# A change to a kernel

A Trainium2 kernel in raw Bass. Each change is traced through the code before it is run; then its result is given, and at the end why.

## The inputs

From the reference program:

~~~python
D_MODEL = 2048
BATCH = 1
SEQ = 128
DEPTH = 2
DEC_BATCH = 1
DEC_SEQ = 128
PAST_LEN = 128
GRID_W = 64
HEAD_DIM = 64
BLK = 128
A_HEADS = 8
A_KV_HEADS = 2
A_GROUP = A_HEADS // A_KV_HEADS
WIN = 128
DIFF_HEADS = 4
DIFF_V_DIM = 2 * HEAD_DIM
NA_HEADS = 8
NA_ROWS = 8
NA_COLS = 16
F_GROUPS = 4
F_GROUP_W = 128
N_BRANCH = 4
BR_W = A_HEADS * HEAD_DIM
IN_W = A_HEADS * HEAD_DIM + 2 * A_KV_HEADS * HEAD_DIM + 2 * DIFF_HEADS * 2 * HEAD_DIM + DIFF_HEADS * DIFF_V_DIM + 3 * NA_HEADS * HEAD_DIM + F_GROUPS * F_GROUP_W
N_GROUPS = 4
EXP_PER_GROUP = 4
N_EXPERTS = N_GROUPS * EXP_PER_GROUP
TOP_K = 2
D_EXPERT = 256
ROPE_BASE = 10000.0
EPS = 1e-6
NEG = -1e30
kernel_name = 'hybrid_diffusion_prefix_trunk_step'
F32 = jnp.float32
_drawn_inputs = setup_inputs
def setup_inputs(seed: int = 0) -> dict:
    key = jax.random.key(seed)
    ks = iter(jax.random.split(key, 40))
    def nrm(shape, scale=1.0):
        return jax.random.normal(next(ks), shape, F32) * scale
    D = D_MODEL
    return {
        'x_prompt': nrm((BATCH, SEQ, D)),
        'x_sample': nrm((DEC_BATCH, DEC_SEQ, D)),
        'cache_attn_k': nrm((DEC_BATCH, DEPTH, PAST_LEN, A_KV_HEADS, HEAD_DIM)),
        'cache_attn_v': nrm((DEC_BATCH, DEPTH, PAST_LEN, A_KV_HEADS, HEAD_DIM)),
        'cache_diff_k': nrm((DEC_BATCH, DEPTH, PAST_LEN, DIFF_HEADS, 2, HEAD_DIM)),
        'cache_diff_v': nrm((DEC_BATCH, DEPTH, PAST_LEN, DIFF_HEADS, DIFF_V_DIM)),
        'cache_na_k': nrm((DEC_BATCH, DEPTH, PAST_LEN, NA_HEADS, HEAD_DIM)),
        'cache_na_v': nrm((DEC_BATCH, DEPTH, PAST_LEN, NA_HEADS, HEAD_DIM)),
        'c': nrm((DEC_BATCH, D)),
        'c_ctx': nrm((D,)),
        'w_mod': nrm((DEPTH, D, 6 * D), D ** -0.5),
        'b_mod': nrm((DEPTH, 6 * D), 0.01),
        'norm1_g': 1.0 + nrm((DEPTH, D), 0.05),
        'w_in': nrm((DEPTH, D, IN_W), D ** -0.5),
        'attn_sink': nrm((DEPTH, A_HEADS)),
        'diff_lambda': nrm((DEPTH, 4, HEAD_DIM), 0.1),
        'diff_sub_g': 1.0 + nrm((DEPTH, DIFF_V_DIM), 0.05),
        'na_rpb': nrm((DEPTH, NA_HEADS, 2 * NA_ROWS - 1, 2 * NA_COLS - 1), 0.1),
        'w_branch': nrm((DEPTH, N_BRANCH, BR_W, D), BR_W ** -0.5),
        'w_gate': nrm((DEPTH, D, N_BRANCH * D), D ** -0.5),
        'b_gate': nrm((DEPTH, N_BRANCH * D), 0.01),
        'w_out': nrm((DEPTH, D, D), D ** -0.5),
        'norm2_g': 1.0 + nrm((DEPTH, D), 0.05),
        'w_router_group': nrm((DEPTH, D, N_GROUPS), D ** -0.5),
        'b_router_group': nrm((DEPTH, N_GROUPS), 0.01),
        'w_router_expert': nrm((DEPTH, D, N_EXPERTS), D ** -0.5),
        'b_router_expert': nrm((DEPTH, N_EXPERTS), 0.01),
        'w_exp_gate': nrm((DEPTH, N_EXPERTS, D, D_EXPERT), D ** -0.5),
        'w_exp_up': nrm((DEPTH, N_EXPERTS, D, D_EXPERT), D ** -0.5),
        'w_exp_down': nrm((DEPTH, N_EXPERTS, D_EXPERT, D), D_EXPERT ** -0.5),
        'final_g': 1.0 + nrm((D,), 0.05),
    }
def setup_inputs(seed=0):
    import zlib
    import numpy as np
    out = dict(_drawn_inputs(seed))
    spreads = {}
    factors = {'b_gate': 3.48,
     'b_router_group': 3.093,
     'attn_sink': 8.0,
     'na_rpb': 2.879,
     'b_router_expert': 3.01}
    for name, (base, spread) in spreads.items():
        noise = np.random.default_rng([zlib.crc32(name.encode()), seed]).standard_normal(out[name].shape)
        drawn = base * np.exp(spread * noise) if base else spread * noise
        out[name] = __import__('jax').numpy.asarray(drawn.astype(out[name].dtype))
    for name, factor in factors.items():
        out[name] = (out[name] * factor).astype(out[name].dtype)
    return out
~~~

## The kernel

This version passes the check below. Parts that the changes do not touch are left out, as marked.

~~~python
import math
from contextlib import ExitStack
import numpy as np
import concourse.bass as bass
from concourse import mybir
F32 = mybir.dt.float32
F32R = mybir.dt.float32r
U32 = mybir.dt.uint32
I32 = mybir.dt.int32
ALU = mybir.AluOpType
ACT = mybir.ActivationFunctionType
AX = mybir.AxisListType
P = 128
TILES = 2
PROMPT, SAMPLE = 0, 1
COLS = 512
KB = 4
RAW_SLOTS = 4
SPLIT_SLOTS = 2
MOD_SLOTS = 4
HALF = 2
HALVES = KB // HALF
HD = 64
EPS = 1e-6
GRID_W = 64
NA_ROWS, NA_COLS = 8, 16
PAD_W = 128
def need(engine, semaphore, count):
    if not (isinstance(count, int) and count <= 0):
        engine.wait_ge(semaphore, count)
class Cursor:
    def __init__(self):
        self.at = {}
        self.loop = None
        self.first = False
    def next(self, name):
        k = self.at.get(name, 0)
        self.at[name] = k + 1
        if self.loop is None:
            return k
        register, first, start, rates = self.loop
        return (register - first) * rates.get(name, 0) + k
    def done(self, name):
        k = self.next(name)
        self.at[name] -= 1
        return k
    def parity(self, name, slots):
        return self.at.get(name, 0) % slots
    def rounds(self, engine, count, body, left_out=None):
# ... lines 50 to 68 left out
def shape_constants():
# ... lines 70 to 87 left out
    which = np.tile(np.arange(16, dtype=np.float32), (P, 1))
    group = np.tile(np.arange(16, dtype=np.float32) // 4, (P, 1))
    order = np.stack([t, t + P], 1).astype(np.float32)
    earlier = (t[:, None] < t[None, :]).astype(np.float32)
    places_in_order = np.concatenate([np.tile(np.arange(2 * P, dtype=np.float32), (P, 1)), earlier], 1)
# ... lines 93 to 99 left out
def trunk(nc, io, places, sizes):
    D = io["x_prompt"].shape[2]
    DEPTH = io["attn_sink"].shape[0]
    NK = D // P
    NE, DE, IN_W = sizes
    NCH = D // COLS
    MODS = 6 * D // COLS
    UPC = NK // KB
    FIRST = 2 * D // COLS
    def mod_stage(l, stage):
        spans = {"fourier": [(l, MODS - 4, MODS - 3)], "attention": [(l, MODS - 3, MODS)]}
        if l + 1 < DEPTH:
            spans = {"fourier": [(l, MODS - 4, MODS - 2)], "attention": [(l, MODS - 2, MODS), (l + 1, 0, 4)],
                     "norm": [(l + 1, 4, FIRST)]}
        return [(m, c) for m, a, b in spans.get(stage, []) for c in range(a, b)]
    DENSE = FIRST // 2
    IN_MODS, GATE_MODS = FIRST, FIRST + DENSE
    DENSE_IN, DENSE_LAYER = DENSE * UPC, 3 * DENSE * UPC
    IN_STORES = 2
    STORES = IN_STORES + NCH
    STAGES = ("fourier", "attention", "norm", "turn back")
    MOD_ORDER = [(0, c) for c in range(FIRST)] + [m for l in range(DEPTH) for s in STAGES for m in mod_stage(l, s)]
    A_H, B_H, C_H = 8, 4, 8
    AQ, AK, AV, BQ, BK, BV, CQ, CK, CV, FF = 0, 512, 640, 768, 1280, 1792, 2304, 2816, 3328, 3840
    IN_CHUNKS = IN_W // COLS
    IN_REST = IN_W - IN_CHUNKS * COLS
    GROUP_N = 4
    PER = NE // GROUP_N
    DOWN = GROUP_N * NCH
    LAYER_CHUNKS = IN_CHUNKS + 1 + (2 * 4 + NCH) * NCH + NE + DOWN
    SORT_UNITS = (0, 0, 1, 1, 1, 1, 1, 3)
    EARLY = range(3, 3 + SPLIT_SLOTS * HALVES)
    W_OUT_SLOTS = {"unit": NCH} | {f"{n}{i}": NCH // RAW_SLOTS for n in ("in", "split") for i in range(RAW_SLOTS)}
    LAM = [0.8 - 0.6 * math.exp(-0.3 * l) for l in range(DEPTH)]
    with ExitStack() as ctx:
        spot = [(nc.sbuf_base + 31) // 32 * 32]
        def place(name, shape, dtype=F32, at=None):
            size = 4 * int(np.prod(shape[1:]))
            where = spot[0] if at is None else at
            t = nc.alloc_sbuf_tensor_at(name, shape, dtype, offset=where)
            if at is None:
                spot[0] += (size + 31) // 32 * 32
            return t
# ... lines 143 to 235 left out
        def constant(name):
            a, n = places[name]
            return const[:, a:a + n]
        ident, mirror, mask = constant("ident"), constant("mirror"), constant("mask")
        fourier = constant("fourier")
        banks = [ctx.enter_context(nc.psum_tensor(f"bank{i}", [P, 512], F32)) for i in range(8)]
# ... lines 242 to 245 left out
        def sem(name):
            return ctx.enter_context(nc.semaphore(name))
# ... lines 248 to 283 left out
        back_turned, back_copied = sem("back_turned"), sem("back_copied")
        sort_summed, slots_high, slots_low = sem("sort_summed"), sem("slots_high"), sem("slots_low")
        slots_kept = sem("slots_kept")
        windows_ready, window_high, window_low = sem("windows_ready"), sem("window_high"), sem("window_low")
        out_sorted_high, out_back, added = sem("out_sorted_high"), sem("out_back"), sem("added")
        def jobs():
            return [(b, t) for b in "ABC" for t in (SAMPLE, PROMPT)]
        def q_blocks(b):
            return 4
        def k_blocks(b):
            return 1 if b == "A" else 4
        def n_blocks(b, t):
            return q_blocks(b) + k_blocks(b) * (2 if t == SAMPLE else 1)
        def heads(b, g):
            if b == "A":
                return [(2 * g + r // 2, 0, r % 2, 2 * g + r // 2 + 4 * (r % 2)) for r in range(4)]
            if b == "B":
                return [(2 * g + r // 2, 2 * g + r // 2, r % 2, 2 * g + r // 2) for r in range(4)]
            return [(2 * g + r // 2, 2 * g + r // 2, r % 2, 4 * g + r) for r in range(4)]
        GROUPS = [(j, b, t, g) for j, (b, t) in enumerate(jobs()) for g in range(2)]
        NG = len(GROUPS)
        TURNS = [(n_blocks(b, t) + 3) // 4 for b, t in jobs()]
        def keys(t):
            return 2 if t == SAMPLE else 1
        def score_row(g, r, t):
            return banks[2 * (g % 2) + r % 2], r // 2 * P * keys(t)
        def value_cols(b, head):
            return (head // 4 * HD, HD) if b == "A" else ((head * P, P) if b == "B" else (head * HD, HD))
        V_AT = {"A": AV, "B": BV, "C": CV}
        BRANCH = {"A": 0, "B": 1, "C": 2, "F": 3}
        def unit(name, i):
            return io[name][bass.ds(i, 1)].rearrange("a p (k n) -> p (a k) n", k=KB)
        def mod_place(l, c, j, slot):
            early = j < HALF and any((l, c) == mod_stage(n, "fourier")[0] for n in range(DEPTH))
            return in_mod_w[:, j, :, :] if early else mod_w[:, slot, :, :]
        rows_dram = nc.dram_tensor("modulation_rows", [DEPTH, 2, TILES * D], F32, kind="Internal").ap()
# ... lines 320 to 323 left out
            def load(src, width=COLS):
                slot = at.parity("unit", RAW_SLOTS)
                at.next("unit")
                need(sp, low_ready[slot], at.next(f"in{slot}") * HALVES)
                sp.dma_start(raw_w[:, slot, :, 0:width], src).then_inc(raw_in[slot], 16)
            def load_mod(l, c, places=range(UPC)):
                for j in places:
                    slot = at.parity("mod_unit", MOD_SLOTS)
                    need(sp, mod_used, at.next("mod_unit") - MOD_SLOTS + 1)
                    sp.dma_start(mod_place(l, c, j, slot), unit("w_mod", (c + l * MODS) * UPC + j)).then_inc(mod_in[slot], 16)
            def load_dense(slots, c, j):
                slot = at.parity("dense", 2)
                need(sp, dense_used, at.next("dense") - 1)
                sp.dma_start(slots[slot], unit("w_mod", c * UPC + j)).then_inc(dense_in[slot], 16)
            def load_mods(chunks, behind=UPC):
                need(sp, unit_used, (at.done("unit") - behind) * HALVES if chunks else 0)
                for l, c in chunks:
                    load_mod(l, c)
# ... lines 342 to 358 left out
                def vectors():
                    sp.dma_start(sub_g[:, l:l + 1], io["diff_sub_g"][l].rearrange("(p a) -> p a", a=1)).then_inc(vectors_in, 16)
                    sp.dma_start(sinks[:, l, :], io["attn_sink"][l:l + 1, :].broadcast_to([P, A_H])).then_inc(vectors_in, 16)
                    sp.dma_start(router_b[:, l, 0:4], io["b_router_group"][l:l + 1, :].broadcast_to([P, 4])).then_inc(vectors_in, 16)
                    sp.dma_start(router_b[:, l, 4:20], io["b_router_expert"][l:l + 1, :].broadcast_to([P, 16])).then_inc(vectors_in, 16)
                def caches():
                    sp.dma_start(cache_a[:, 0, :], io["cache_attn_k"][0, l].rearrange("s h d -> s (h d)")).then_inc(cache_a_in, 16)
                    sp.dma_start(cache_a[:, 1, :], io["cache_attn_v"][0, l].rearrange("s h d -> s (h d)")).then_inc(cache_a_in, 16)
                    sp.dma_start(cache_bc[:, 0, :], io["cache_diff_k"][0, l].rearrange("s h m d -> s (h m d)")).then_inc(cache_bc_in, 16)
                    sp.dma_start(cache_bc[:, 1, :], io["cache_diff_v"][0, l].rearrange("s h d -> s (h d)")).then_inc(cache_bc_in, 16)
                    sp.dma_start(lam_in[:, :, :], io["diff_lambda"][l:l + 1].broadcast_to([P, 4, HD])).then_inc(lam_in_s, 16)
# ... lines 370 to 392 left out
                def mod_unit(d, i):
                    load_dense([in_mod_w[:, z, :, :] for z in range(2)], l * MODS + IN_MODS + d, i)
# ... lines 395 to 441 left out
                def load_rows(row, which):
                    sp.dma_start(row[:, :, :].rearrange("p t n -> p (t n)"),
                                 rows_dram[l, which:which + 1, :].broadcast_to([P, TILES * D])).then_inc(rows_in, 16)
                def gate_mod(n, e):
                    load_dense([z[:, :, :] for z in gate_mod_w], l * MODS + GATE_MODS + NCH * (e // UPC) + n, e % UPC)
                def w_out(quarter):
                    for m in range(NCH):
                        load(unit("w_out", (m + l * NCH) * UPC + quarter))
                at.rounds(sp, NCH, gates, W_OUT_SLOTS)
                w_out(NCH - 1)
                def merge():
                    sp.wait_ge(dense_used, DENSE_LAYER * (l + 1))
                    sp.dma_start(router_raw[:, :, 0:4], io["w_router_group"][l].rearrange("(k p) n -> p k n", p=P)).then_inc(router_in, 16)
                    sp.dma_start(router_raw[:, :, 4:20], io["w_router_expert"][l].rearrange("(k p) n -> p k n", p=P)).then_inc(router_in, 16)
                    sp.wait_ge(dense_stored, STORES * (l + 1))
                    load_rows(gate_row, 1)
                merge()
                def routing():
                    sp.dma_start(numbers[:, :], io["numbers"]).then_inc(numbers_in, 16)
                    load_mods(mod_stage(l, "norm") + mod_stage(l, "turn back"))
# ... lines 462 to 471 left out
                def down(n):
                    for j in range(NE * DE // P // KB):
                        load(unit("w_exp_down", (n + l * NCH) * (NE * DE // P // KB) + j))
# ... lines 475 to 485 left out
        def _(act):
# ... lines 487 to 496 left out
            def pass_unit():
                slot = at.parity("unit", RAW_SLOTS)
                at.next("unit")
                at.next(f"in{slot}")
            def split_ahead():
                slot, part, u = at.parity("unit", RAW_SLOTS), at.parity("unit", SPLIT_SLOTS), at.done("unit")
                act.wait_ge(raw_in[slot], at.done(f"in{slot}") * 16 + 16)
                for h in range(HALVES):
                    act.wait_ge(unit_used, (u - SPLIT_SLOTS) * HALVES + h + 1)
                    ks = slice(h * HALF, (h + 1) * HALF)
                    act.activation(high_w[:, part, ks, :], raw_w[:, slot, ks, :], ACT.Copy).then_inc(high_ready, 1)
            def split_early(half):
                if half == 0:
                    act.wait_ge(raw_in[at.parity("unit", RAW_SLOTS)], at.done(f"in{at.parity('unit', RAW_SLOTS)}") * 16 + 16)
                slot, part, u = at.parity("unit", RAW_SLOTS), at.parity("unit", SPLIT_SLOTS), at.done("unit")
                act.wait_ge(unit_used, (u - SPLIT_SLOTS) * HALVES + half + 1)
                ks = slice(half * HALF, (half + 1) * HALF)
                act.activation(high_w[:, part, ks, :], raw_w[:, slot, ks, :], ACT.Copy).then_inc(high_ready, 1)
                if half == HALVES - 1:
                    at.next("unit")
                    at.next(f"in{slot}")
            def mods_done():
                act.wait_ge(mod_used, mods_done.units)
            mods_done.units = UPC * FIRST
            def tile_squares(part, t, dst):
                cols = slice((part + 1) * COLS if part else 0, (part + 2) * COLS)
                act.activation(dst[:, t, cols], x[:, t, cols], ACT.Square, accum_out=parts_sq[:, t, part:part + 1]).then_inc(squares, 1)
            def sum_squares(part):
                for t in range(TILES):
                    tile_squares(part, t, square)
# ... lines 527 to 549 left out
            for l in range(DEPTH):
# ... lines 551 to 602 left out
                def out_copy(first, step, t, source, scale=1.0):
                    n = at.next("out")
                    dst = br_high[:, first:first + step * (source.shape[1] - 1) + 1:step, t, :]
                    act.activation(dst, source, ACT.Copy, scale=scale).then_inc(out_high, 1)
# ... lines 607 to 685 left out
                def gate_pair(b):
                    return (l * LAYER_CHUNKS + IN_CHUNKS + 1 + 2 * b) % 2
                def sigmoids(b, after, done_s, width=COLS):
                    act.wait_ge(unit_used, (at.done("unit") - after) * HALVES)
                    need(act, chunk_read, at.done("chunk") - 1)
                    for t in range(TILES):
                        done = act.activation(sig[:, t, 0:width], banks[2 * b + t][:, 0:width], ACT.Sigmoid)
                    done.then_inc(done_s, 1)
                def copy_rows():
                    act.wait_ge(rows_turned, l + 1)
                    act.activation(row_t[:, :], turn_banks[0][0:2 * TILES * NK, 0:P], ACT.Copy).then_inc(rows_copied, 1)
                    act.wait_ge(rows_copied, l + 1)
                    act.dma_start(rows_dram[l].rearrange("a (q n) -> (a q) n", n=P), row_t[:, :]).then_inc(rows_out, 16)
# ... lines 699 to 717 left out
                        at.next("chunk")
                        if b == 1 and not at.first:
                            w_out_splits()
                def merged_copies():
                    for t in range(TILES):
                        act.wait_ge(merged_turned, at.next("merged") + 1)
                        act.activation(merged_t_high[:, :, t, :], turn_banks[t][:, :].rearrange("p (k n) -> p k n", n=P), ACT.Copy).then_inc(merged_high, 1)
                def w_out_splits():
                    for m in range(NCH):
                        split_high()
                        at.next("chunk")
                at.rounds(act, NCH, gates, W_OUT_SLOTS | {"chunk": NCH, "merged": TILES})
                split_high()
                split_high()
                merged_copies()
                split_high()
                split_high()
                at.at["chunk"] += NCH
                for part in range(3):
                    act.wait_ge(chunk_read, at.done("chunk") - 2 + part)
                    sum_squares(part)
                act.wait_ge(root_ready, 2 * l + 2)
                for g in (2, 3):
                    cols = slice(g * COLS, (g + 1) * COLS)
                    act.activation(normed[:, SAMPLE, cols], x[:, SAMPLE, cols], ACT.Copy, scale=rstd[:, SAMPLE:SAMPLE + 1]).then_inc(act_normed, 1)
                for g in range(KB):
                    act.wait_ge(norm_turned, 2 * KB * l + 2 * g + 2)
                    for k in range(KB):
                        kk = g * KB + k
                        done = act.activation(by_token_t[:, kk, SAMPLE, :], norm_banks[(2 * g + 1) % 4][:, k * P:(k + 1) * P], ACT.Identity,
                                              bias=mod[:, l, 48 + kk, SAMPLE:SAMPLE + 1], scale=scale_t[:, kk, SAMPLE:SAMPLE + 1])
                    done.then_inc(act_full, 1)
                def copy_back(i):
                    act.wait_ge(back_turned, at.next("back_turned") + 1)
                    act.activation(by_token[:, i % 2, i // 2 * COLS:(i // 2 + 1) * COLS], token_banks[i][:, :], ACT.Copy).then_inc(back_copied, 1)
                for i in range(2 * KB):
                    copy_back(i)
                act.wait_ge(route_top, 2 * l + 1)
                for t in range(TILES):
                    done = act.activation(route[:, t, 64:68], route[:, t, 0:4], ACT.Exp, bias=route[:, t, 41:42],
                                          accum_out=route[:, t, 42:43])
                done.then_inc(route_exp, 1)
                act.wait_ge(route_top, 2 * l + 2)
                act.activation(route[:, :, 43:44], route[:, :, 43:44], ACT.Exp).then_inc(route_exp, 1)
                mods_done.units += UPC * len(mod_stage(l, "norm") + mod_stage(l, "turn back"))
                for q in range(NK // 2):
                    act.wait_ge(sort_summed, NK // 2 * l + q + 1)
                    src = banks[2 + q % 2][:, :].rearrange("p (k n) -> p k n", k=2)
                    act.activation(win_high[:, 2 * q:2 * q + 2, :], src[:, :, 0:P], ACT.Copy).then_inc(slots_high, 1)
                    act.activation(by_slot[:, 2 * q:2 * q + 2, :], src, ACT.Copy).then_inc(slots_kept, 1)
                    if mod_stage(l, "norm"):
                        continue
                    if q == EARLY[0]:
                        mods_done()
                    if q in EARLY:
                        split_early((q - EARLY[0]) % HALVES)
                if mod_stage(l, "norm"):
                    mods_done()
                    for q in EARLY:
                        split_early((q - EARLY[0]) % HALVES)
                def unsort_copies():
                    act.wait_ge(unsort_turned, l + 1)
                    for h in range(2):
                        act.activation(unsort[:, 2 * h:2 * h + 2, :, :].rearrange("p g t n -> p (g t n)"), turn_banks[h][:, :], ACT.Copy).then_inc(unsort_ready, 1)
                    act.activation(unsort_rest[:, :, :].rearrange("p t n -> p (t n)"), mod_bank[:, 0:TILES * P], ACT.Copy).then_inc(unsort_ready, 1)
                def gate_values(pair, after):
                    act.wait_ge(unit_used, (at.done("unit") - after) * HALVES)
                    need(act, chunk_read, at.done("chunk") - 1)
                    for t in range(TILES):
                        done = act.activation(sig[:, t, 0:DE], banks[2 * pair + t][:, 0:DE], ACT.Silu)
                    done.then_inc(gate_ready, 1)
                def hid_copy(e):
                    act.wait_ge(hid_turned, at.next("hid") + 1)
                    act.activation(hid_high[:, :, :, :].rearrange("p k t n -> p (k t n)")[:, bass.ds(e * 512, 512)],
                                   turn_banks[hid_copy.bank][:, :], ACT.Copy).then_inc(hid_high_ready, 1)
                def window_piece(j, first):
                    at.next("window")
                    if first is not None:
                        act.wait_ge(unit_used, (at.done("unit") - UPC + 1) * HALVES)
                        ks = slice(j * KB, (j + 1) * KB)
                        act.activation(win_high[:, ks, :], by_slot[:, ks, bass.ds(first, P)], ACT.Copy).then_inc(window_high, 1)
                def experts(g):
                    first = None if at.first else act.value_load(spans[0:1, 0, bass.ds(g * PER, 1)], min_val=0, max_val=P)
                    for h in range(PER):
                        later = h or not at.first
                        for j in range(UPC):
                            if h == 0:
                                window_piece(j, first)
                            if at.first and h == 0 and j < SPLIT_SLOTS:
                                at.next(f"in{at.parity('unit', RAW_SLOTS)}")
                                at.next("unit")
                                continue
                            split_high()
                            if at.first and h == 1 and j == 2:
                                unsort_copies()
                            if j == 1 and later:
                                gate_values((l * LAYER_CHUNKS + LAYER_CHUNKS - DOWN + h + 1) % 2, 2)
                        hid_copy.bank = (h + 1) % 2
                        if later:
                            hid_copy(g * PER + (h - 1))
                        else:
                            at.next("hid")
                        at.next("chunk")
                at.at["unit"] -= SPLIT_SLOTS
                for i in range(SPLIT_SLOTS):
                    at.at[f"in{(at.at['unit'] + i) % RAW_SLOTS}"] -= 1
                for name, n in (("hid", 1), ("window", UPC)):
                    at.at[name] = at.at.get(name, 0) - n
                act.wait_ge(sort_ready, l + 1)
                at.rounds(act, GROUP_N, experts)
                first_pair = (l * LAYER_CHUNKS + LAYER_CHUNKS - DOWN) % 2
                def sorted_out(pair, after):
                    n = at.next("sorted_out")
                    act.wait_ge(unit_used, (at.done("unit") - after) * HALVES)
                    need(act, out_back, n)
                    for t in range(TILES):
                        act.activation(sorted_high[:, t, :], banks[2 * pair + t][:, :], ACT.Copy).then_inc(out_sorted_high, 1)
# ... lines 835 to 867 left out
        def _(dve):
# ... lines 869 to 879 left out
            def split_ahead(*halves):
                slot, part, u = at.parity("unit", RAW_SLOTS), at.parity("unit", SPLIT_SLOTS), at.done("unit")
                for h in halves:
                    dve.wait_ge(high_ready, u * HALVES + h + 1)
                    ks = slice(h * HALF, (h + 1) * HALF)
                    dve.tensor_tensor(low_w[:, part, ks, :], raw_w[:, slot, ks, :], high_w[:, part, ks, :].bitcast(F32),
                                      ALU.subtract).then_inc(low_ready[slot], 1)
            def unit_rows(i):
                dve.drain()
                dve.tensor_copy(unit_cond, cond[:, bass.ds(i * KB, KB), 0:2])
            def dense_wait():
                slot = at.parity("dense", 2)
                at.next("dense")
                dve.wait_ge(dense_in[slot], at.next(f"dense_in{slot}") * 16 + 16)
                return slot
            def dense_product(acc, weights, row, fresh):
                if fresh:
                    return dve.tensor_scalar(acc, weights, row, None, ALU.mult)
                return dve.scalar_tensor_tensor(acc, weights, row, acc, ALU.mult, ALU.add)
            def dense_copy(row, bank):
                dve.wait_ge(dense_rowed, at.next("dense_copy") + 1)
                dve.tensor_copy(row, bank[:, :]).then_inc(dense_copied, 1)
            def dense_store(layer, chunks, bank):
                dve.wait_ge(dense_turned, at.next("dense_store") + 1)
                sums = bank[:, :].rearrange("p (k d w z) -> p d k w z", d=2, w=2, z=32)
                for d, c in enumerate(chunks):
                    own = mod[:, layer, bass.ds(4 * c, 4), :]
                    done = dve.tensor_tensor(own, own, sums[:, d, :, :, 0], ALU.add)
                done.then_inc(dense_stored, 1)
            def split_early(half):
                slot, part, u = at.parity("unit", RAW_SLOTS), at.parity("unit", SPLIT_SLOTS), at.done("unit")
                dve.wait_ge(high_ready, u * HALVES + half + 1)
                ks = slice(half * HALF, (half + 1) * HALF)
                dve.tensor_tensor(low_w[:, part, ks, :], raw_w[:, slot, ks, :], high_w[:, part, ks, :].bitcast(F32),
                                  ALU.subtract).then_inc(low_ready[slot], 1)
                if half == HALVES - 1:
                    at.next("unit")
            def mod_copy():
                m = at.next("mod_copy")
                dve.wait_ge(mod_used, m * UPC + UPC)
                need(dve, mod_turned, m)
                dve.tensor_copy(mod_sums[:, :], mod_bank[:, :]).then_inc(mod_copied, 1)
# ... lines 922 to 929 left out
            def mod_step(units):
                for unit in range(max(units, 1)):
                    if at.done("mod_store") < at.done("mod_copy"):
                        mod_store(*MOD_ORDER[at.done("mod_store")])
                    if units:
                        at.at["mod_unit"] = at.done("mod_unit") + 1
                    if at.done("mod_unit") // UPC > at.done("mod_copy"):
                        mod_copy()
# ... lines 938 to 945 left out
            def scale_quarters(l, g, n):
                ks = slice(g * KB, (g + n) * KB)
                return dve.scalar_tensor_tensor(scale_t[:, ks, :], mod[:, l, NK + g * KB:NK + (g + n) * KB, :], 1.0,
                                                gains[:, 2 * l, ks].unsqueeze(2).broadcast_to([P, n * KB, 2]), ALU.add, ALU.mult)
            def scaled_quarters(quarters=range(KB)):
                for g in quarters:
                    for t in range(TILES):
                        cols = slice(g * COLS, (g + 1) * COLS)
                        dve.tensor_scalar(normed[:, t, cols], x[:, t, cols], rstd[:, t:t + 1], None, ALU.mult).then_inc(quarter_scaled, 1)
            def low_quarter(l, g):
                for t in range(TILES):
                    dve.wait_ge(norm_high, 2 * KB * l + TILES * g + t + 1)
                    dst = slice(g * KB, (g + 1) * KB)
                    dve.tensor_tensor(in_low[:, dst, t, :], full[:, t, :].rearrange("p (k n) -> p k n", n=P),
                                      in_high[:, dst, t, :].bitcast(F32), ALU.subtract).then_inc(norm_low, 1)
# ... lines 961 to 1004 left out
            for l in range(DEPTH):
# ... lines 1006 to 1185 left out
                def proj_pair(b):
                    return (l * LAYER_CHUNKS + IN_CHUNKS + 2 + 2 * b) % 2
# ... lines 1188 to 1198 left out
                def merged_rest():
                    for t in range(TILES):
                        dve.wait_ge(merged_high, at.next("merged") + 1)
                        dve.tensor_tensor(merged_t_low[:, :, t, :], turn_banks[t][:, :].rearrange("p (k n) -> p k n", n=P),
                                          merged_t_high[:, :, t, :].bitcast(F32), ALU.subtract).then_inc(merged_low, 1)
# ... lines 1204 to 1217 left out
                def gate_mod_store(n):
                    dense_store(l, [GATE_MODS + NCH * c + n for c in range(2)], mod_bank)
# ... lines 1220 to 1308 left out
                dve.tensor_tensor(route[:, :, 24:40], route[:, :, 24:40], route[:, :, 48:64], ALU.add)
                dve.drain()
                best(slice(24, 40))
                dve.tensor_tensor(route[:, :, 43:44], picked[:, :, 1:2], picked[:, :, 0:1], ALU.subtract).then_inc(route_top, 1)
                dve.tensor_copy(route[:, :, 44:46], picked_at[:, :, 0:2])
                earlier, rank = ranks[:, 32:59], ranks[:, 64:66]
                same = ranks[:, 72:80].rearrange("p (t g) -> p t g", t=2)
                place_in = ranks[:, 80:88].rearrange("p (t g) -> p t g", t=2)
                count, one_window, first = ranks[:, 96:100], ranks[:, 100:104], ranks[:, 104:108]
                in_window = ranks[:, 112:120].rearrange("p (t g) -> p t g", t=2)
                dve.wait_ge(keys_spread, l + 1)
                dve.tensor_copy(earlier, banks[4][:, 64:91])
                dve.drain()
                ends = earlier[:, 22:27]
                before = earlier[:, 0:18].rearrange("p (t n) -> p t n", t=2)[:, :, 0:4]
                dve.tensor_tensor(place_in, before, ends[:, 0:4].unsqueeze(1).broadcast_to([P, TILES, GROUP_N]), ALU.add)
                dve.tensor_tensor(count, ends[:, 1:5], ends[:, 0:4], ALU.subtract)
                dve.drain()
                dve.tensor_tensor(same, place_in, groups_of[:, :, 0:4], ALU.mult)
                dve.tensor_scalar(one_window, count, float(P), None, ALU.is_le)
                dve.drain()
                dve.tensor_reduce(rank, same, AX.X, ALU.add)
                dve.scalar_tensor_tensor(first, ends[:, 0:4], float(P), one_window, ALU.min, ALU.mult)
                dve.drain()
                dve.wait_ge(numbers_in, 16 * (l + 1))
                for t in range(TILES):
                    dve.tensor_scalar(sort[:, t, :], numbers[:, 0:2 * P], rank[:, t:t + 1], None, ALU.is_equal)
                for i, v in enumerate((first, count)):
                    done = dve.tensor_copy(spans[:, i, :].rearrange("p (g e) -> p g e", g=GROUP_N),
                                           v.unsqueeze(2).broadcast_to([P, GROUP_N, PER]))
                done.then_inc(sort_ready, 1)
                dve.tensor_tensor(in_window, rank.unsqueeze(2).broadcast_to([P, TILES, GROUP_N]),
                                  first.unsqueeze(1).broadcast_to([P, TILES, GROUP_N]), ALU.subtract)
                dve.wait_ge(route_exp, 2 * l + 2)
                dve.tensor_scalar(route[:, :, 46:47], route[:, :, 43:44], 1.0, None, ALU.add)
                dve.tensor_copy(route[:, :, 47:48], route[:, :, 42:43])
                dve.drain()
                dve.reciprocal(route[:, :, 46:48], route[:, :, 46:48])
                dve.drain()
                dve.tensor_tensor(route[:, :, 46:47], route[:, :, 46:47], route[:, :, 47:48], ALU.mult)
                dve.drain()
                dve.tensor_tensor(route[:, :, 47:48], route[:, :, 46:47], route[:, :, 43:44], ALU.mult)
                dve.drain()
                for t in range(TILES):
                    dve.tensor_scalar(comb[:, t, :], constant("which"), route[:, t, 44:45], route[:, t, 46:47], ALU.is_equal, ALU.mult)
                    dve.tensor_scalar(route[:, t, 48:64], constant("which"), route[:, t, 45:46], route[:, t, 47:48], ALU.is_equal, ALU.mult)
                dve.drain()
                dve.tensor_tensor(comb[:, :, :], comb[:, :, :], route[:, :, 48:64], ALU.add).then_inc(comb_ready, 1)
                for t in range(TILES):
                    for g in range(GROUP_N):
                        done = dve.tensor_scalar(sort_windows[:, t, g, :], numbers[:, 0:P], in_window[:, t, g:g + 1], None, ALU.is_equal)
                done.then_inc(windows_ready, 1)
                mod_step(len(mod_stage(l, "norm")) * UPC // 4)
                for q in range(NK // 2):
                    dve.wait_ge(slots_kept, NK // 2 * l + q + 1)
                    src = banks[2 + q % 2][:, :].rearrange("p (k n) -> p k n", k=2)[:, :, 0:P]
                    dve.tensor_tensor(win_low[:, 2 * q:2 * q + 2, :], src, win_high[:, 2 * q:2 * q + 2, :].bitcast(F32), ALU.subtract).then_inc(slots_low, 1)
                    if not mod_stage(l, "norm"):
                        if q in EARLY:
                            split_early((q - EARLY[0]) % HALVES)
                    elif q:
                        mod_step(SORT_UNITS[q])
                if mod_stage(l, "norm"):
                    mod_step(0)
                    for q in EARLY:
                        split_early((q - EARLY[0]) % HALVES)
                def comb_copy():
                    dve.wait_ge(comb_sorted, l + 1)
                    dve.tensor_copy(comb[:, :, :].rearrange("p t e -> p (t e)"), banks[4][:, 0:TILES * NE])
                    dve.drain()
                def hidden(pair, e):
                    n = at.next("hidden")
                    dve.wait_ge(gate_ready, n + 1)
                    need(dve, hid_turned, n)
                    for t in range(TILES):
                        done = dve.scalar_tensor_tensor(prod[:, t, DE:2 * DE], banks[2 * pair + t][:, DE:2 * DE], comb[:, t, bass.ds(e, 1)],
                                                        sig[:, t, 0:DE], ALU.mult, ALU.mult)
                    done.then_inc(chunk_read, 1)
                def hid_rest(e, bank):
                    dve.wait_ge(hid_high_ready, at.next("hid") + 1)
                    cols = bass.ds(e * 512, 512)
                    dve.tensor_tensor(hid_low[:, :, :, :].rearrange("p k t n -> p (k t n)")[:, cols], turn_banks[bank][:, :],
                                      hid_high[:, :, :, :].rearrange("p k t n -> p (k t n)")[:, cols].bitcast(F32),
                                      ALU.subtract).then_inc(hid_stored, 1)
                first_pair = (l * LAYER_CHUNKS + LAYER_CHUNKS - DOWN) % 2
                def window_piece(j, first):
                    n = at.next("window")
                    if first is not None:
                        dve.wait_ge(window_high, n + 1)
                        ks = slice(j * KB, (j + 1) * KB)
                        dve.tensor_tensor(win_low[:, ks, :], by_slot[:, ks, bass.ds(first, P)], win_high[:, ks, :].bitcast(F32),
                                          ALU.subtract).then_inc(window_low, 1)
                def experts(g):
                    first = None if at.first else dve.value_load(spans[0:1, 0, bass.ds(g * PER, 1)], min_val=0, max_val=P)
                    for h in range(PER):
                        later = h or not at.first
                        for j in range(UPC):
                            if h == 0:
                                window_piece(j, first)
                            if at.first and h == 0 and j < SPLIT_SLOTS:
                                at.next("unit")
                            else:
                                split_low()
                            if at.first and h == 1 and j == 1:
                                comb_copy()
                            if j == 1:
                                if later:
                                    hidden((first_pair + h + 1) % 2, g * PER + (h - 1))
                                else:
                                    at.next("hidden")
                        if later:
                            hid_rest(g * PER + (h - 1), (h + 1) % 2)
                        else:
                            at.next("hid")
                for name, n in (("hidden", 1), ("hid", 1), ("window", UPC), ("unit", SPLIT_SLOTS)):
                    at.at[name] = at.at.get(name, 0) - n
                dve.drain()
                at.rounds(dve, GROUP_N, experts)
                def sorted_rest(pair):
                    n = at.next("sorted_rest")
                    need(dve, out_back, n)
# ... lines 1430 to 1433 left out
                def apply_gain(cols):
                    dve.drain()
                    for t in range(TILES):
                        done = dve.tensor_tensor(gained[:, t, cols], x[:, t, cols], final_gain[:, cols], ALU.mult)
                    return done
# ... lines 1439 to 1491 left out
        def _(pe):
# ... lines 1493 to 1528 left out
            def mod_turn():
                pe.wait_ge(mod_copied, at.next("mod_turn") + 1)
                for k in range(4):
                    done = turn(mod_bank, k * P, mod_sums[:, k * P:(k + 1) * P])
                done.then_inc(mod_turned, 1)
            def mod_step(units):
                for unit in range(max(units, 1)):
                    if at.done("mod_unit") // UPC > at.done("mod_turn"):
                        mod_turn()
                    if units:
                        mod_units(1)
            def dense_rows(bank, acc, count):
                pe.wait_ge(dense_used, count)
                for d in range(2):
                    for w in range(2):
                        i = 2 * d + w
                        done = pe.matmul(bank[32 * i:32 * i + 32, :], ones_first, acc[:, d, w, :], start=True, stop=True)
                done.then_inc(dense_rowed, 1)
            def dense_turn(bank, row):
                pe.wait_ge(dense_copied, at.next("dense_turn") + 1)
                for k in range(4):
                    done = turn(bank, k * P, row[:, k * P:(k + 1) * P])
                done.then_inc(dense_turned, 1)
            def turn(bank, col, src, width=P):
                return pe.transpose(bank[:, col:col + width], src, ident[0:src.shape[0], 0:src.shape[0]])
            def keep_clock(bank, operand, products):
                for _ in range(products):
                    pe.matmul(bank[:, :], operand[:, 0:P], operand, start=True, stop=True)
# ... lines 1557 to 1620 left out
            for l in range(DEPTH):
# ... lines 1622 to 1625 left out
                def before_unit(j):
                    if l and j + 1 < KB:
                        turn_quarter(l, j + 1)
                    pe.wait_ge(norm_low, 2 * KB * l + TILES * (j + 1))
                def w_in_pair(i):
                    for h in range(2):
                        chunk(in_high, in_low, 0, NK, before=before_unit if at.first and h == 0 else None)
# ... lines 1633 to 1735 left out
                def turn_normed():
                    pe.wait_ge(sub_ready, at.next("sub") + 1)
                    for h in range(B_H):
                        done = turn(banks[4], h * P, p_t[:, h, :])
                    done.then_inc(sub_turned, 1)
# ... lines 1741 to 1759 left out
                def turn_rows():
                    pe.wait_ge(row_cols_ready, l + 1)
                    pe.transpose(turn_banks[0][0:2 * TILES * NK, 0:P], row_cols[:, :, :, :].rearrange("p a w k -> p (a w k)"),
                                 ident).then_inc(rows_turned, 1)
                def gate_bias(pair, b):
                    if b == 0:
                        pe.wait_ge(bg_ready, at.next("bg") + 1)
                    for t in range(TILES):
                        pe.matmul(banks[2 * pair + t][:, :], pick[:, b, :], bg_split[:, :], start=False, stop=False)
# ... lines 1769 to 1775 left out
                def w_out():
                    pe.wait_ge(merged_low, at.done("merged"))
                    for m in range(NCH):
                        chunk(merged_t_high, merged_t_low, 0, KB)
# ... lines 1780 to 1810 left out
                def tile_chunk(between, ends=None):
                    pair = at.parity("chunk", 2)
                    need(pe, chunk_read, at.next("chunk") - 1)
                    part, slot = at.parity("unit", SPLIT_SLOTS), at.parity("unit", RAW_SLOTS)
                    at.next("unit")
                    u = at.next(f"split{slot}")
                    for t in range(TILES):
                        out = banks[2 * pair + t][:, :]
                        for k in range(KB):
                            if t == 0 and k % HALF == 0:
                                pe.wait_ge(low_ready[slot], u * HALVES + k // HALF + 1)
                            pe.matmul(out, merged_t_high[:, k, t, :], high_w[:, part, k, :], start=k == 0, stop=False)
                            pe.matmul(out, merged_t_high[:, k, t, :], low_w[:, part, k, :], start=False, stop=False)
                            done = pe.matmul(out, merged_t_low[:, k, t, :], high_w[:, part, k, :], start=False, stop=k == KB - 1)
                            if t and k % HALF == HALF - 1:
                                done.then_inc(unit_used, 1)
                        if t == 0:
                            if ends is not None:
                                done.then_inc(ends, 1)
                            between()
                def merged_ends():
                    dense_turn(mod_bank, dense_row)
                    pe.wait_ge(merged_low, at.done("merged"))
                pe.wait_ge(merged_low, at.done("merged") - 1)
                tile_chunk(merged_ends)
                for m in range(1, NCH):
                    chunk(merged_t_high, merged_t_low, 0, KB)
                pe.wait_ge(dense_stored, STORES * (l + 1))
                pe.wait_ge(router_in, 32 * (l + 1))
                keep_clock(turn_banks[0], in_high[:, 0:2, :, :].rearrange("p k t n -> p (k t n)"), 24)
                mods = len(mod_stage(l, "norm")) * UPC // 16
                norm2(l, mods)
                for i in range(2, 6):
                    turn_back(l, i)
                mod_step(0)
                pe.wait_ge(keys_ready, l + 1)
                pe.wait_ge(numbers_in, 16 * (l + 1))
                pe.wait_ge(ones_ready, l + 1)
                groups_of = ranks[:, 0:18].rearrange("p (t n) -> p t n", t=2)
                earlier = numbers[:, 2 * P:3 * P]
                pe.matmul(banks[4][:, 64:73], earlier, groups_of[:, 0, :], start=True, stop=True)
                pe.matmul(banks[4][:, 73:82], earlier, groups_of[:, 1, :], start=True, stop=False)
                pe.matmul(banks[4][:, 73:82], ones[:, :], groups_of[:, 0, :], start=False, stop=True)
                for t in range(TILES):
                    done = pe.matmul(banks[4][:, 82:91], ones[:, :], groups_of[:, t, :], start=t == 0, stop=t == 1)
                done.then_inc(keys_spread, 1)
                for i in range(6, 2 * KB):
                    turn_back(l, i)
                    for _ in range(2):
                        mod_step(mods)
                pe.wait_ge(sort_ready, l + 1)
                pe.wait_ge(back_copied, 2 * KB * (l + 1))
                for q in range(NK // 2):
                    need(pe, slots_low, NK // 2 * l + q - 1)
                    for k in range(2):
                        for t in range(TILES):
                            kk = 2 * q + k
                            done = pe.matmul(banks[2 + q % 2][:, k * 2 * P:(k + 1) * 2 * P], by_token[:, t, kk * P:(kk + 1) * P], sort[:, t, :],
                                             start=t == 0, stop=t == 1)
                    done.then_inc(sort_summed, 1)
                    if q == 1:
                        counts = [pe.value_load(spans[0:1, 1, g * PER:g * PER + 1], min_val=0, max_val=2 * P) for g in range(GROUP_N)]
                    if q:
                        mod_step(mods * SORT_UNITS[q])
                mod_step(0)
                pe.wait_ge(slots_low, NK // 2 * (l + 1))
                def sort_outputs():
                    pe.wait_ge(comb_ready, l + 1)
                    pe.wait_ge(windows_ready, l + 1)
                    for g in range(GROUP_N):
                        for t in range(TILES):
                            pe.matmul(banks[4][:, g * PER:(g + 1) * PER], sort_windows[:, t, g, :], comb[:, t, g * PER:(g + 1) * PER], start=t == 0, stop=t == 1)
                    for t in range(TILES):
                        done = pe.matmul(banks[4][:, NE:2 * NE], sort[:, t, P:2 * P], comb[:, t, :], start=t == 0, stop=t == 1)
                    done.then_inc(comb_sorted, 1)
                    for g in range(GROUP_N):
                        for t in range(TILES):
                            turn(turn_banks[g // 2], (g % 2 * TILES + t) * P, sort_windows[:, t, g, :])
                    for t in range(TILES):
                        done = turn(mod_bank, t * P, sort[:, t, P:2 * P])
                    done.then_inc(unsort_turned, 1)
                def of_windows(count, body):
                    start = dict(at.at)
                    def own(*windows):
                        at.at = dict(start)
                        body(windows)
                    with pe.If(count <= P):
                        own(0)
                    with pe.Else():
                        own(0, 1)
                def hid_turn(bank, half):
                    n = at.next("hid")
                    pe.wait_ge(chunk_read, at.done("chunk") - half)
                    need(pe, hid_stored, n - 1)
                    for k in range(2):
                        for t in range(TILES):
                            done = turn(turn_banks[bank], (k * 2 + t) * P, prod[:, t, DE + k * P:DE + (k + 1) * P])
                    done.then_inc(hid_turned, 1)
                def expert_chunk(turned_bank, piece, windows):
                    pair = at.parity("chunk", 2)
                    need(pe, chunk_read, at.next("chunk") - 1)
                    for j in range(UPC):
                        if j == 2 and turned_bank is not None:
                            if at.first:
                                pe.wait_ge(unsort_ready, 3 * (l + 1))
                            hid_turn(turned_bank, 1)
                        if piece is not None:
                            pe.wait_ge(window_low, piece + j)
                        part, slot = at.parity("unit", SPLIT_SLOTS), at.parity("unit", RAW_SLOTS)
                        at.next("unit")
                        u = at.next(f"split{slot}")
                        for k in range(KB):
                            if k % HALF == 0:
                                pe.wait_ge(low_ready[slot], u * HALVES + k // HALF + 1)
                            kk = j * KB + k
                            high, low = high_w[:, part, k, :], low_w[:, part, k, :]
                            out = banks[2 * pair][:, :]
                            pe.matmul(out, win_high[:, kk, :], high, start=kk == 0, stop=False)
                            pe.matmul(out, win_high[:, kk, :], low, start=False, stop=False)
                            done = pe.matmul(out, win_low[:, kk, :], high, start=False, stop=kk == NK - 1)
                            if 1 in windows:
# ... lines 1932 to 1979 left out
                def back(out, g, sorted_chunks, last=False):
                    pe.wait_ge(chunk_read, sorted_chunks)
                    if g == 0:
                        need(pe, added, at.next("back") - 1)
                    of_windows(counts[g], lambda windows: back_products(out, g, windows, last))
# ... lines 1985 to 2001 left out
            def norm_root(n):
                pool.wait_ge(mean_ready, n + 1)
                pool.tensor_tensor(rstd, sum_sq, minus_half[:, 0:TILES], ALU.pow).then_inc(root_ready, 1)
# ... lines 2005 to 2016 left out
def kernel(**inputs):
# ... lines 2018 to 2026 left out
    def units(name, w):
        k, n = w.shape[-2:]
        cols = min(COLS, n)
        w = w.reshape(-1, k // (KB * P), KB, P, n // cols, cols)
        arrays[name] = np.ascontiguousarray(w.transpose(0, 4, 1, 3, 2, 5)).reshape(-1, P, KB * cols)
# ... lines 2032 to 2050 left out
    io = {n: nc.dram_tensor("in_" + n, a.shape, F32, kind="ExternalInput").ap() for n, a in arrays.items()}
    io |= {n: nc.dram_tensor("out_" + n, s, F32, kind="ExternalOutput").ap() for n, s in outs.items()}
# ... lines 2053 to 2056 left out
~~~

## The check

Each version is built for the chip and then run in the instruction-level simulator with its race detector on. The run must end, and the outputs must be finite and agree with the reference within bounds. A version can fail by a data race, a semaphore race, a deadlock, NaN or inf, wrong values, a read of memory that it has not written, or a refusal by the build. The simulator fills memory that was never written with NaN and refuses most reads of bytes that still belong to an earlier tile.

## Change 1, to the kernel above

~~~diff
--- before.py
+++ after.py
@@ -769,12 +769,14 @@
                         continue
                     if q == EARLY[0]:
                         mods_done()
-                    if q in EARLY:
+                    if q in EARLY[:-1]:
                         split_early((q - EARLY[0]) % HALVES)
                 if mod_stage(l, "norm"):
                     mods_done()
                     for q in EARLY:
                         split_early((q - EARLY[0]) % HALVES)
+                else:
+                    split_early(HALVES - 1)
                 def unsort_copies():
                     act.wait_ge(unsort_turned, l + 1)
                     for h in range(2):
@@ -1360,11 +1362,11 @@
                 done.then_inc(windows_ready, 1)
                 mod_step(len(mod_stage(l, "norm")) * UPC // 4)
                 for q in range(NK // 2):
-                    dve.wait_ge(slots_kept, NK // 2 * l + q + 1)
+                    dve.wait_ge(slots_high, NK // 2 * l + q + 1)
                     src = banks[2 + q % 2][:, :].rearrange("p (k n) -> p k n", k=2)[:, :, 0:P]
                     dve.tensor_tensor(win_low[:, 2 * q:2 * q + 2, :], src, win_high[:, 2 * q:2 * q + 2, :].bitcast(F32), ALU.subtract).then_inc(slots_low, 1)
                     if not mod_stage(l, "norm"):
-                        if q in EARLY:
+                        if q in EARLY[:-1]:
                             split_early((q - EARLY[0]) % HALVES)
                     elif q:
                         mod_step(SORT_UNITS[q])
@@ -1372,6 +1374,8 @@
                     mod_step(0)
                     for q in EARLY:
                         split_early((q - EARLY[0]) % HALVES)
+                else:
+                    split_early(HALVES - 1)
                 def comb_copy():
                     dve.wait_ge(comb_sorted, l + 1)
                     dve.tensor_copy(comb[:, :, :].rearrange("p t e -> p (t e)"), banks[4][:, 0:TILES * NE])
@@ -1862,6 +1866,7 @@
                 pe.wait_ge(back_copied, 2 * KB * (l + 1))
                 for q in range(NK // 2):
                     need(pe, slots_low, NK // 2 * l + q - 1)
+                    need(pe, slots_kept, NK // 2 * l + q - 1)
                     for k in range(2):
                         for t in range(TILES):
                             kk = 2 * q + k
@@ -1874,6 +1879,7 @@
                         mod_step(mods * SORT_UNITS[q])
                 mod_step(0)
                 pe.wait_ge(slots_low, NK // 2 * (l + 1))
+                pe.wait_ge(slots_kept, NK // 2 * (l + 1))
                 def sort_outputs():
                     pe.wait_ge(comb_ready, l + 1)
                     pe.wait_ge(windows_ready, l + 1)
~~~

### Trace

1. The hunks in order.
 - ACT, sort loop: `if q in EARLY:` becomes `if q in EARLY[:-1]:`, and an `else:` after the loop runs `split_early(HALVES - 1)`. Touches `raw_w`, `high_w`, `high_ready` and the unit counters.
 - DVE, sort loop: the wait before reading `banks[2 + q % 2]` moves from `slots_kept` to `slots_high`.
 - DVE: the same `EARLY[:-1]` and trailing `split_early(HALVES - 1)`. Touches `low_w`, `low_ready`.
 - PE, sort loop: adds `need(pe, slots_kept, NK // 2 * l + q - 1)`.
 - PE, after the loop: adds `pe.wait_ge(slots_kept, NK // 2 * (l + 1))`.

2. Early splits on ACT. `EARLY = range(3, 3 + 2 * 2)` is 3..6, so `EARLY[:-1]` is 3, 4, 5. The halves are (q-3)%2 = 0, 1, 0. The call that used to run at q=6 had half 1, and `HALVES - 1` is 1, so the trailing call is the same one, now after q=7. Is it also reached for l=0? There `mod_stage(0, "norm")` is [(1,4)..(1,7)], not empty: the `if` branch runs all four and the `else` does not. For l=1 the list is empty and the `else` runs. Each layer makes four calls and advances `unit` by 2, as before. `mods_done()` still runs at q=3.

3. Early splits on DVE. The halves again run 0, 1, 0, then 1 after q=7. Its waits are `high_ready` >= u*2+half+1, and ACT makes those increments in the same order. Could the delayed half stall the sort? ACT's q=7 copies wait for `sort_summed` 16 at l=1. PE's q=7 product needs `slots_low` and `slots_kept` at 8+6=14, which q=5 gives. Neither depends on the last early half. ACT's final half waits on `unit_used` for units consumed before the sort, as it did at q=6. No cycle arises.

4. PE reuse of a bank. NK is 16, so NK//2 is 8. At l=0 with q=0 and q=1 the counts are -1 and 0, and `need` skips them. At q=2, PE overwrites `banks[2]` after `slots_low` >= 1 and `slots_kept` >= 1: the DVE read and the second ACT read of q=0 have both ended. At q=7 both counts are 6, which covers q=5 on `banks[3]`. At l=1, q=0 the counts are 7, already passed. Each semaphore has one incrementing engine, so the counts identify the copies. The write-after-read hazard that the changed DVE wait opens is closed by these lines, and the final `pe.wait_ge(slots_kept, ...)` covers q=6 and q=7.

5. DVE against ACT on one bank. For each q, ACT issues
 `act.activation(win_high[...], src[:, :, 0:P], ACT.Copy).then_inc(slots_high, 1)`
 and then
 `act.activation(by_slot[...], src, ACT.Copy).then_inc(slots_kept, 1)`.
 Both read `banks[2 + q % 2]`. At l=0, q=0 the first copy takes 256 elements per partition and raises `slots_high` to 1. The second reads all 512 columns of `banks[2]`, on all 128 partitions.
 DVE now passes at `slots_high` >= 1 and runs `dve.tensor_tensor(win_low[...], src, win_high[...].bitcast(F32), ALU.subtract)`, whose `src` is columns 0..127 and 256..383 of the same `banks[2]`. Data dependence is met: `win_high` is complete. Does anything hold DVE until ACT's second read ends? The old wait, `slots_kept` >= q+1, did so; the new line does not, and the PE waits constrain only PE. DVE has no other wait between the two.

6. Is a pair of reads harmless here? The Trainium skill's PSUM page says that two different engines on one bank and quadrant at the same time raise `PSUM_COLLISION`, ScalarE read with VectorE read included, with wrong data for colliding readers. Here every quadrant is shared. The overlap is also likely in time: the increment releases DVE just as ACT proceeds to its 512-element read, with no wait between ACT's two copies. A middle trip, q=4 at l=0, repeats it on `banks[2]` with `slots_high` 5; the last, q=7, on `banks[3]` with 8. It recurs in all 16 trips over two layers.

7. SBUF side. `by_slot` is written by ACT's second copy. Its later DVE reader, `window_piece`, waits for `window_high`, incremented by an ACT instruction that itself reads `by_slot`. DVE's `src` is the bank, not `by_slot`, so the earlier release exposes no unwritten bytes. `win_low` and `win_high` are touched by DVE and ACT in the old order, and PE reads them after the final `slots_low` wait. In this step only the PSUM side stays open.

8. Weighing. The split reordering balances and the PE waits cover bank reuse. What remains is the ACT read of `banks[2 + q % 2]` into `by_slot` running unordered beside the DVE read of the same bank, first met at l=0, q=0. Values would be right if both reads were served, so the remaining doubt is whether the detector reports two reads on one bank. The forecast is a PSUM bank conflict, reported as a race.

Verdict before the run: it fails with a data race (chance of passing: 17 in 100).

### Result

The version failed with a data race.

~~~text
PsumBankConflict: PSUM bank conflict (core 0): DVE READ(bank2) and the earlier Activation READ(bank2) both use PSUM bank 2, partitions 0-31, and nothing orders them: the earlier instruction is Activation instruction #526 and engine DVE is only synchronized with Activation instructions through #525.
Prior Instruction I-2996 : ACT Activation out=[dt.float32@by_slot_56_set:[[4096, 128], [1, 512]]] in=[dt.float32@bank2_set:[[512, 128], [1, 512]], 0, 1, 0] func=ActivationFunctionType.Copy  update:S[slots_kept]++1
Current Instruction I-7174 : DVE TensorTensor wait:S[slots_high]>=1 out=[dt.float32r@win_low_59_set:[[2048, 128], [1, 256]]] in=[dt.float32@bank2_set:[[512, 128], [256, 2], [1, 128]], dt.float32@win_high_58_set:[[2048, 128], [1, 256]]] op=AluOpType.subtract  update:S[slots_low]++1
~~~

## Trying a fix

Steps 5 and 6 found it: `slots_high` >= 1 orders DVE only through Activation #525, while #526, the `slots_kept` copy, reads bank 2. A repair must order both reads; making ACT's second copy wait on `slots_low` keeps DVE's earlier release.

~~~diff
--- before.py
+++ after.py
@@ -765,4 +765,5 @@
                     src = banks[2 + q % 2][:, :].rearrange("p (k n) -> p k n", k=2)
                     act.activation(win_high[:, 2 * q:2 * q + 2, :], src[:, :, 0:P], ACT.Copy).then_inc(slots_high, 1)
+                    act.wait_ge(slots_low, NK // 2 * l + q + 1)
                     act.activation(by_slot[:, 2 * q:2 * q + 2, :], src, ACT.Copy).then_inc(slots_kept, 1)
                     if mod_stage(l, "norm"):
~~~

Each bank now goes from ACT's first copy to DVE and back to ACT, then to PE through both counts. The new risk is a deadlock: DVE's subtraction q needs only `slots_high` q+1 and earlier work, and its split of that trip follows the subtraction, so no cycle shows. At l=1 the target runs 9 to 16, matching DVE's eight increments. Left-out lines and the delayed last split leave some doubt. Chance of passing: 88 in 100.

The patched version passed the check.

The pass confirms that the conflict is gone and that the new ACT wait causes no deadlock under the check; the patched version was not run on a chip. The patch cures the fault: the two reads of a bank are now ordered, and DVE keeps its earlier release at `slots_high`. It gives up any overlap of ACT's second copy with DVE's subtraction. No run tested either PE wait alone.

## Why change 1 failed

The deciding rule, on the Trainium skill's PSUM page, is that two engines must not access one bank and quadrant at the same time, two reads included. The message shows that the check reports such a pair when nothing orders it. Before the change, DVE's wait on `slots_kept` put its read behind both ACT copies.

On a chip. The reads would do harm if they overlap: that page reports error status and mostly wrong data for colliding ScalarE and VectorE reads. This kernel was not run on a chip.

The trace in hindsight. Steps 5 and 6 decided it and hold: step 5 found the missing order, and step 6 brought the rule for two reads. The result settles the doubt left in step 8: the detector does report two reads on one bank. The patched version keeps the moved early splits, which agrees with steps 2 and 3. The deciding finding rested on no left-out line. Step 3's remark that the units were consumed before the sort leans on `chunk` and `split_high`, whose bodies are not printed; the pass met no deadlock there.

To carry over. When a wait on a PSUM consumer moves to an earlier semaphore of the same producer engine, check which later instructions of that engine still touch the bank, reads included. Data readiness alone does not make the earlier release safe.
